# A change to a kernel

A Trainium2 kernel in raw Bass. Each change is traced through the code before it is run; then its result is given, and at the end why.

## The inputs

From the reference program:

~~~python
D_MODEL = 1024
BATCH = 1
SEQ = 512
DEPTH = 4
N_MIXERS = 4
EPS = 1e-6
CONV_WIDTH = 1024
CONV_K = 3
FOX_HEADS = 8
FOX_HEAD_DIM = 128
FOX_WIDTH = FOX_HEADS * FOX_HEAD_DIM
Q_BLOCK = 128
GDN_HEADS = 8
GDN_HEAD_DIM = 128
GDN_WIDTH = GDN_HEADS * GDN_HEAD_DIM
GDN_CONV_K = 4
GDN_CHUNK = 64
SWA_HEADS = 16
SWA_KV_HEADS = 4
SWA_GROUP = SWA_HEADS // SWA_KV_HEADS
SWA_HEAD_DIM = 64
SWA_WIDTH = SWA_HEADS * SWA_HEAD_DIM
SWA_KV_WIDTH = SWA_KV_HEADS * SWA_HEAD_DIM
WINDOW = 128
ROPE_THETA = 10000.0
N_CONV_LAYERS = (DEPTH + 3) // 4
N_FOX_LAYERS = (DEPTH + 2) // 4
N_GDN_LAYERS = (DEPTH + 1) // 4
N_SWA_LAYERS = DEPTH // 4
DEPTH_2 = 2
N_MIXERS_2 = 2
PLE_DIM = 256
D_FF = 4 * D_MODEL
HG_KDIM = 128
HG_HEADS = D_MODEL // HG_KDIM
HG_VDIM = D_MODEL // HG_HEADS
HG_QK = HG_HEADS * HG_KDIM
HG_V = HG_HEADS * HG_VDIM
HG_CHUNK = 64
N_HGRN = (DEPTH_2 + 1) // 2
MLA_HEADS = 16
MLA_Q_RANK = 384
MLA_KV_RANK = 256
MLA_NOPE = 128
MLA_ROPE = 64
MLA_V = 128
ROPE_BASE = 10000.0
def setup_inputs(seed=0):
    out = dict(first_inputs(seed))
    for name, value in second_inputs(seed + 1).items():
        if name != "x":
            out[name + "_2"] = value
    return out
def setup_inputs(seed=0):
    import zlib
    import numpy as np
    out = dict(_drawn_inputs(seed))
    spreads = {}
    factors = {'swa_sinks': 8.0, 'mla_q_norm_2': 5.824}
    for name, (base, spread) in spreads.items():
        noise = np.random.default_rng([zlib.crc32(name.encode()), seed]).standard_normal(out[name].shape)
        drawn = base * np.exp(spread * noise) if base else spread * noise
        out[name] = __import__('jax').numpy.asarray(drawn.astype(out[name].dtype))
    for name, factor in factors.items():
        out[name] = (out[name] * factor).astype(out[name].dtype)
    return out
~~~

## The kernel

This version passes the check below. Parts that the changes do not touch are left out, as marked.

~~~python
import math
from contextlib import ExitStack
import concourse.bass as bass
import numpy as np
from concourse import mybir
F32 = mybir.dt.float32
F32R = mybir.dt.float32r
I32 = mybir.dt.int32
ALU = mybir.AluOpType
ACT = mybir.ActivationFunctionType
AX = mybir.AxisListType
P = 128
S = 512
D = 1024
DT = D // P
EPS = 1e-6
NEG = -1.0e30
SLOTS = 4
AHEAD = SLOTS - 1
CH = 64
NCH = S // CH
H8 = 8
# ... lines 23 to 73 left out
def param_columns():
    at, cols = 0, {}
# ... lines 76 to 90 left out
FIRST_JOB = {}
N_JOBS = 0
for _name, _n in JOBS:
    FIRST_JOB[_name] = N_JOBS
# ... lines 95 to 102 left out
FIRST_SPLIT, _t = {}, 0
for _name, _n in SPLITS:
    FIRST_SPLIT[_name] = _t
# ... lines 106 to 117 left out
XSTEPS = ["load", "conv", "fox", "gdn", "swa", "final", "hg", "mlp0", "ple0", "mla", "mlp1", "ple1"]
X_DONE = {name: (k + 1) * DT for k, name in enumerate(XSTEPS)}
SUMMED = {"conv": "load", "fox": "conv_out", "gdn": "fox_out", "swa": "gdn_out", "hg": "swa_out", "final": "swa_squares",
          "hg_post": "hg_out", "mla_post": "mla_outb"}
SUMMED_BY = {phase: stage for stage, phase in SUMMED.items()}
RAW = {"conv": (4, "norm_w", 0), "fox": (2, "norm_w", DT), "gdn": (2, "norm_w", 2 * DT), "swa": (2, "norm_w", 3 * DT),
# ... lines 124 to 135 left out
        self.eng, self.sem, self.base, self.k = eng, sem, 0, 0
# ... lines 137 to 143 left out
        self.base, self.k, self.per = self.entry + i * per, 0, per
    def leave(self, trips):
        assert self.k == self.per, (self.k, self.per)
        self.base, self.k = self.entry + trips * self.per, 0
def at(buf, i, n=None):
    return buf[:, bass.ds(i, 1), :].rearrange("p a n -> p (a n)")
# ... lines 150 to 166 left out
        def sem(name):
            if name not in sems:
                sems[name] = ctx.enter_context(nc.semaphore(name))
            return sems[name]
        K = Names()
        K.nc, K.sem, K.cols, K.out, K.weights, K.x_t, K.p_t, K.masks = nc, sem, cols, out, weights, x_t, p_t, masks
        K.consts_in, K.params_in, K.positions, K.positions_2, K.sinks_in = consts, params, positions, positions_2, sinks
        K.const, K.const_r = both("const", [P, n_const])
        K.param = sb("param", [P, n_params])
        K.sinks = sb("sink_rows", [P, 16])
        K.hg_cols = sb("hg_columns", [P, 2 * DT])
        K.raw = sb("weights_raw", [P, SLOTS, D])
        K.w_hi = sb("weights_high", [P, SLOTS, D], F32R)
        K.w_lo = sb("weights_low", [P, SLOTS, D], F32R)
        K.X = sb("residual", [P, DT, S])
        K.M = sb("mixed", [P, DT, S])
        K.act_hi = sb("activations_high", [P, 2 * DT, S], F32R)
        K.act_lo = sb("activations_low", [P, 2 * DT, S], F32R)
        K.ident_r = sb("ident_r", [P, P], F32R)
        K.mask_r = sb("mask_r", [P, 2 * P], F32R)
        K.sel_r = sb("select_rows", [P, 2, P], F32R)
        K.sq = sb("squares", [P, 2, S])
        K.rstd, K.rstd_r = both("rstd", [P, S])
        K.root, K.root_r = both("root", [P, S])
        K.y, K.y_r = both("to_split", [P, 2, S])
        K.work = sb("work", [P, WORK])
        K.ps = [ctx.enter_context(nc.psum_tensor(f"bank{k}", [P, S], F32)) for k in range(8)]
        K.job_sems = dict(raw=[sem(f"raw_full{k}") for k in range(SLOTS)], high=sem("weights_high_ready"),
                          low=sem("weights_low_ready"), done=sem("jobs_done"),
                          bank=[sem(f"bank_free{k}") for k in range(SLOTS)])
# ... lines 197 to 199 left out
        K.c = c
        K.col = lambda name, j: K.param[:, cols[name] + j:cols[name] + j + 1]
# ... lines 202 to 260 left out
            e.eng, e.K, e.steps = dve, K, Chain(dve, sem("vector_steps"))
            for k in range(SLOTS):
                dve.sem_inc(K.job_sems["bank"][k], 1)
# ... lines 264 to 266 left out
            dve.wait_ge(sem("x_ready"), X_DONE[stages[-1]])
            dve.sem_inc(sem("finished"), 1)
def weight_high(e, c, i=None):
    js, s, off = e.K.job_sems, c % SLOTS, 0 if i is None else i
    e.eng.wait_ge(js["raw"][s], off * 16 + 16 * (c // SLOTS + 1))
    if c >= SLOTS:
        e.eng.wait_ge(js["done"], off * SLOTS + c - SLOTS + 1)
    e.K.nc.scalar.activation(e.K.w_hi[:, s, :], e.K.raw[:, s, :], ACT.Copy).then_inc(js["high"], 1)
def weight_low(e, c, i=None):
    K, s, off = e.K, c % SLOTS, 0 if i is None else i
# ... lines 277 to 287 left out
def job_wait(e, c, i=None):
    off = 0 if i is None else i
    e.eng.wait_ge(e.K.job_sems["done"], off * SLOTS + c + 1)
def bank_of(e, c):
    return e.K.ps[c % SLOTS]
def release(e, c):
    e.eng.sem_inc(e.K.job_sems["bank"][c % SLOTS], 1)
# ... lines 295 to 303 left out
    K, s = e.K, c % SLOTS
# ... lines 305 to 318 left out
    e.eng.wait_ge(e.K.sem("split_done"), FIRST_SPLIT[stage] + n)
def split_high(e, stage, k, tile, src):
    e.eng.wait_ge(e.K.sem("y_done"), FIRST_SPLIT[stage] + k + 1)
# ... lines 322 to 325 left out
                                ALU.subtract).then_inc(e.K.sem("split_done"), 1)
STAT_BANK = 7
def stat_scalar(e, stage, source, ready):
    K, (n, feats) = e.K, STAT_SIZE[stage]
# ... lines 330 to 339 left out
    K = e.K
# ... lines 341 to 343 left out
    K, (n, _) = e.K, STAT_SIZE[stage]
# ... lines 345 to 360 left out
def inverse_root(e, out, tmp, src, bias=None):
    e.steps.step(e.K.nc.scalar.activation(tmp, src, ACT.Ln, bias=e.K.c("eps") if bias is None else bias))
    e.steps.wait()
    return e.K.nc.scalar.activation(out, tmp, ACT.Exp, scale=-0.5)
def root_scalar(e, stage):
    K, (n, _) = e.K, STAT_SIZE[stage]
# ... lines 367 to 375 left out
def norm_split_vector(e, stage, split, source, weight, col0, n, tile0=0, free_after=None):
    K = e.K
# ... lines 378 to 382 left out
                e.eng.wait_ge(K.sem("split_done"), FIRST_SPLIT[split] + max(k - 1, 0))
            K.nc.vector.scalar_tensor_tensor(K.y[:, k % 2, :], source[:, k, :], K.col(weight, col0 + k), K.rstd[:, :],
                                             ALU.mult, ALU.mult).then_inc(K.sem("y_done"), 1)
        if k:
            split_low(e, split, k - 1, tile0 + k - 1, K.y[:, (k - 1) % 2, :])
def norm_split_parts(e, split, n, tile0=0):
# ... lines 389 to 391 left out
def norm_split_scalar(e, split, n, tile0=0):
# ... lines 393 to 400 left out
    K = e.K
    e.eng.wait_ge(K.sem("split_high_done"), FIRST_SPLIT[stage + "_raw"] + k + 1)
    K.nc.vector.scalar_tensor_tensor(K.act_lo[:, k, :], K.X[:, k, :], raw_col(K, stage, k), K.act_hi[:, k, :].bitcast(F32),
                                     ALU.mult, ALU.subtract).then_inc(K.sem("split_done"), 1)
def raw_opening(e, stage, c, sum_at=1):
    K = e.K
# ... lines 407 to 419 left out
    K, (n, _) = e.K, STAT_SIZE[stage]
# ... lines 421 to 427 left out
def renorm_vector(e, stage, c, fix_at=4):
    K, v, order = e.K, e.K.nc.vector, list(RAW).index(stage)
    jobs, split = RAW[stage][0], stage + "_h"
    stat_vector(e, stage)
    for k in range(DT + 1):
        if k == fix_at:
            for r in range(jobs):
                e.eng.wait_ge(K.sem("opened"), OPENED[stage] + r + 1)
                bank = bank_of(e, c + r)[:, :]
                v.tensor_tensor(bank, bank, K.rstd[:, :], ALU.mult).then_inc(K.job_sems["done"], 1)
        if k < DT:
            if k < EARLY:
                e.eng.wait_ge(K.sem("raw_used"), order * EARLY + k + 1)
            else:
                e.eng.wait_ge(K.sem("opened"), OPENED[stage] + jobs)
            e.eng.wait_ge(K.sem("split_done"), FIRST_SPLIT[split] + max(k - 1, 0))
            v.scalar_tensor_tensor(K.y[:, k % 2, :], K.X[:, k, :], raw_col(K, stage, k), K.rstd[:, :], ALU.mult, ALU.mult) \
                .then_inc(K.sem("y_done"), 1)
        if k:
            split_low(e, split, k - 1, k - 1, K.y[:, (k - 1) % 2, :])
        yield
# ... lines 449 to 453 left out
    e.eng.wait_ge(e.K.sem("x_ready"), X_DONE[XSTEPS[XSTEPS.index(stage) - 1]] - DT + k + 1)
# ... lines 455 to 464 left out
def out_pe(e, phase, split, tiles=B_TILES, skip=0):
    c0 = FIRST_JOB[phase]
# ... lines 467 to 475 left out
        c0 = FIRST_JOB[phase]
        self.e, self.c0, self.split, self.n = e, c0, split, n
# ... lines 478 to 490 left out
def ahead_act(e, phase, done=0):
    c0 = FIRST_JOB[phase]
    if SUMMED_BY.get(phase) in RAW:
# ... lines 494 to 505 left out
    K, n, first = e.K, i * SLOTS + r, FIRST_SQUARE[stage]
# ... lines 507 to 511 left out
        e.eng.wait_ge(K.sem("x_ready"), n + X_DONE[step] - DT + 1)
# ... lines 513 to 516 left out
def add_square(e, stage, i, r):
    K, n, first = e.K, i * SLOTS + r, FIRST_SQUARE[stage]
    e.eng.wait_ge(K.sem("square_ready"), n + first + 1)
    e.eng.wait_ge(K.sem("square_used"), n + first)
    K.nc.vector.tensor_tensor(K.root[:, :], K.root[:, :], K.sq[:, (first + r) % 2, :], ALU.add) \
        .then_inc(K.sem("square_used"), 1)
def out_residual_dve(e, phase):
    K, c0, v, stage = e.K, FIRST_JOB[phase], e.K.nc.vector, SUMMED_BY[phase]
# ... lines 525 to 533 left out
        e.eng.sem_inc(K.sem("x_ready"), 1)
# ... lines 535 to 544 left out
    e.eng.sem_inc(K.sem("y_done"), DT)
def conv_pe(e):
    c0 = FIRST_JOB["conv"]
# ... lines 548 to 559 left out
    K, b, c0 = e.K, conv_buffers(e.K), FIRST_JOB["conv"]
# ... lines 561 to 601 left out
        e.eng.wait_ge(K.sem("y_done"), i + FIRST_SPLIT["conv_y"] + 1)
        K.nc.scalar.activation(at(K.act_hi, i + DT), K.y[:, 0, :], ACT.Copy).then_inc(K.sem("split_high_done"), 1)
    ahead_act(e, "conv_out", 1)
def conv_dve(e):
    K, b, c0, v = e.K, conv_buffers(e.K), FIRST_JOB["conv"], e.K.nc.vector
# ... lines 607 to 621 left out
    e.eng.sem_inc(K.sem("x_ready"), DT)
    e.eng.sem_inc(K.sem("y_done"), DT)
# ... lines 624 to 632 left out
    v.tensor_copy(K.mask_r[:, :], K.M[:, 0, 0:2 * P]).then_inc(K.sem("masks_ready"), 1)
# ... lines 634 to 637 left out
    with e.eng.Fori(0, DT) as i:
        e.steps.enter(i, 6)
        e.steps.wait()
        e.eng.wait_ge(K.sem("split_done"), i + FIRST_SPLIT["conv_y"])
        e.steps.step(v.tensor_copy(b.taps, K.param[:, bass.ds(i * 3 + K.cols["conv_w_conv"], 3)]))
        job_wait(e, c0 + 2, i)
# ... lines 644 to 658 left out
        v.tensor_tensor(K.y[:, 0, :], b.t, b.z, ALU.mult).then_inc(K.sem("y_done"), 1)
        split = FIRST_SPLIT["conv_y"]
        e.eng.wait_ge(K.sem("split_high_done"), i + split + 1)
        v.tensor_tensor(at(K.act_lo, i + DT), K.y[:, 0, :], at(K.act_hi, i + DT).bitcast(F32),
                        ALU.subtract).then_inc(K.sem("split_done"), 1)
        e.steps.leave(DT)
    out_residual_dve(e, "conv_out")
def evacuated(e, c, i=None):
    off = 0 if i is None else i
    e.eng.wait_ge(e.K.job_sems["bank"][c % SLOTS], off + c // SLOTS + 2)
# ... lines 669 to 677 left out
def y_pair_scalar(e, split, i):
    e.eng.wait_ge(e.K.sem("y_done"), i + FIRST_SPLIT[split] + 1)
    e.K.nc.scalar.activation(at(e.K.act_hi, i + DT), e.K.y[:, 0, :], ACT.Copy).then_inc(e.K.sem("split_high_done"), 1)
def y_pair_vector(e, split, i):
    e.eng.wait_ge(e.K.sem("split_high_done"), i + FIRST_SPLIT[split] + 1)
    e.K.nc.vector.tensor_tensor(at(e.K.act_lo, i + DT), e.K.y[:, 0, :], at(e.K.act_hi, i + DT).bitcast(F32),
                                ALU.subtract).then_inc(e.K.sem("split_done"), 1)
def fox_buffers(K):
    b = Names()
    (b.q, b.k, b.v, b.z, b.neg_c, b.x, b.e, b.sel, b.v_tok, b.p, b.pt, b.mx, b.nmax, b.sum, b.rec, b.mask, b.lowest) = carve(
        K, (S,), (S,), (S,), (S,), (S,), (S,), (S,), (P,), (QT, P), (2, S), (QT, S), (QT,), (QT,), (QT,), (QT,), (S,), (1,))
# ... lines 689 to 693 left out
def fox_pe(e):
    K, b, nc, c0 = e.K, fox_buffers(e.K), e.K.nc, FIRST_JOB["fox"]
# ... lines 696 to 701 left out
    def head(i, more):
        fill = all_parts(*[job_parts(e, c0 + 3 + r, i) for r in range(4 if more else 1)])
        if not more:
            fill = all_parts(fill, begun.chunks())
        evacuated(e, c0 + 2, i)
        e.eng.wait_ge(K.sem("fox_t_used"), i * 5 + 1)
        settle(e)
        for t in range(QT):
            ins = nc.tensor.transpose(tb[:, t * P:(t + 1) * P], b.v[:, t * P:(t + 1) * P], K.c("ident"))
        ins.then_inc(K.sem("fox_t_ready"), 1)
        evacuated(e, c0, i)
        evacuated(e, c0 + 1, i)
        e.eng.wait_ge(K.sem("fox_sel"), i + 1)
        def scores(q):
            bank, n = K.ps[4 + q % 2], (q + 1) * P
            e.eng.wait_ge(K.sem("fox_s_used"), i * QT + q + 1)
            settle(e)
            nc.tensor.matmul(bank[:, 0:n], b.q[:, q * P:n], b.k[:, 0:n], start=True, stop=False)
            nc.tensor.matmul(bank[:, 0:n], b.pick, b.rows[:, 0:n], start=False, stop=True) \
                .then_inc(K.sem("fox_s_ready"), 1)
        def transposed(q):
            e.eng.wait_ge(K.sem("fox_p_ready"), i * QT + q + 1)
            e.eng.wait_ge(K.sem("fox_t_used"), i * 5 + q + 2)
            settle(e)
            for t in range(q + 1):
                ins = nc.tensor.transpose(tb[:, t * P:(t + 1) * P], b.p[:, q % 2, t * P:(t + 1) * P], K.c("ident"))
            ins.then_inc(K.sem("fox_t_ready"), 1)
        for step, q, parts in ((scores, 0, 1), (scores, 1, 4), (transposed, 0, 2), (scores, 2, 3), (transposed, 1, 2),
                               (scores, 3, 4), (transposed, 2, 4), (transposed, 3, 2)):
            step(q)
            take(fill, parts)
        e.eng.wait_ge(K.sem("fox_t_used"), i * 5 + 6)
        e.eng.wait_ge(K.sem("fox_o_used"), i + 1)
        settle(e)
        for t in range(QT):
            ins = nc.tensor.matmul(K.ps[OUT_BANK][:, t * P:S], b.v_tok[:, t, :], b.pt[:, t, t * P:S],
                                   start=t == 0, stop=t == QT - 1)
        ins.then_inc(K.sem("fox_o_ready"), 1)
        take(fill, 10)
# ... lines 741 to 745 left out
def fox_act(e):
    K, b, nc, c0, cf = e.K, fox_buffers(e.K), e.K.nc, FIRST_JOB["fox"], FIRST_JOB["fox_f"]
# ... lines 748 to 756 left out
    def head(i, more):
        for r in range(3):
            job_wait(e, c0 + r, i)
            nc.scalar.activation((b.q, b.k, b.v)[r], bank_of(e, c0 + r)[:, :], ACT.Copy,
                                 scale=P ** -0.5 if r == 0 else 1.0).then_inc(K.job_sems["bank"][(c0 + r) % SLOTS], 1)
        weight_high(e, c0 + 3 + AHEAD, i)
        for q in range(QT):
            e.eng.wait_ge(K.sem("fox_nmax"), i * QT + q + 1)
            if q >= 2:
                e.eng.wait_ge(K.sem("fox_t_ready"), i * 5 + q)
            nc.scalar.activation(b.p[:, q % 2, 0:(q + 1) * P], K.ps[4 + q % 2][:, 0:(q + 1) * P], ACT.Exp,
                                 bias=b.nmax[:, q:q + 1], accum_out=b.sum[:, q:q + 1]).then_inc(K.sem("fox_e"), 1)
            if more and q >= 2:
                weight_high(e, c0 + q + 2 + AHEAD, i)
        job_wait(e, c0 + 3, i)
        nc.scalar.activation(b.z, bank_of(e, c0 + 3)[:, :], ACT.Silu).then_inc(K.job_sems["bank"][(c0 + 3) % SLOTS], 1)
        if not more:
            weight_high(e, FIRST_JOB["fox_out"] + AHEAD)
        y_pair_scalar(e, "fox_y", i)
        if more:
            weight_high(e, c0 + 6 + AHEAD, i)
# ... lines 778 to 781 left out
def fox_dve(e):
    K, b, nc, c0, cf, st = e.K, fox_buffers(e.K), e.K.nc, FIRST_JOB["fox"], FIRST_JOB["fox_f"], e.steps
# ... lines 784 to 786 left out
    job_wait(e, cf)
# ... lines 788 to 814 left out
    with e.eng.Fori(0, H8) as i:
# ... lines 816 to 818 left out
        v.tensor_copy(b.v_tok, tb[:, :].rearrange("p (a b) -> p a b", a=QT)).then_inc(K.sem("fox_t_used"), 1)
        def top(q):
# ... lines 821 to 826 left out
            v.tensor_scalar(b.nmax[:, q:q + 1], b.mx[:, q:q + 1], -1.0, None, ALU.mult).then_inc(K.sem("fox_nmax"), 1)
# ... lines 828 to 843 left out
        e.eng.wait_ge(K.sem("split_done"), i + FIRST_SPLIT["fox_y"])
        v.tensor_tensor(K.y[:, 0, :], K.ps[OUT_BANK][:, :], b.z, ALU.mult).then_inc(K.sem("y_done"), 1)
# ... lines 846 to 876 left out
def job_with_waits(e, c, i, tiles, split, skip=0):
    parts = job_parts(e, c, i, tiles)
    for k in range(len(tiles)):
        split_wait(e, split, k + 1 + skip)
        next(parts)
def opening(e, c, split, tiles=A_TILES):
    pair = [job_parts(e, c + r, None, tiles) for r in range(2)]
    for k in range(len(tiles)):
        split_wait(e, split, k + 1)
        for parts in pair:
            next(parts)
def job_parts(e, c, i=None, tiles=A_TILES, signal=None):
    K, s, dst = e.K, c % SLOTS, bank_of(e, c)[:, :]
    job_start(e, c, i, 1)
    for k, t in enumerate(tiles):
# ... lines 892 to 897 left out
        if k == len(tiles) - 1:
            ins.then_inc(K.sem(signal) if signal else K.job_sems["done"], 1)
        yield ins
def take(parts, n):
    for _ in range(n):
        next(parts, None)
# ... lines 904 to 906 left out
GC = 128
NG = S // GC
# ... lines 909 to 923 left out
    b.qd, b.o, b.r, b.gates, b.tmp = (m[:, k * S:(k + 1) * S] for k in range(3, 8))
# ... lines 925 to 937 left out
def gdn_pe(e):
# ... lines 939 to 954 left out
    def norm_sum(part, j, c):
        e.eng.wait_ge(K.sem("gdn_square"), j * 2 + part + 1)
        mm(bank_of(e, c)[:, :], ones, b.t[:, part, :], start=True, stop=True).then_inc(K.sem("gdn_norm_sum"), 1)
# ... lines 958 to 962 left out
    def head(i, more):
# ... lines 964 to 1096 left out
def gdn_act(e):
# ... lines 1098 to 1105 left out
    def fetch(r, i=None):
        j, c = (0, c0 + r) if i is None else (i + 1, c0 + 4 + r)
        job_wait(e, c, i)
        act(b.u[:, r, 3:515], bank_of(e, c)[:, :], ACT.Copy).then_inc(K.sem("gdn_fetched"), 1)
# ... lines 1110 to 1112 left out
    def silu(part, i=None):
        j = 0 if i is None else i + 1
        e.eng.wait_ge(K.sem("gdn_conv"), j * 3 + part + 1)
        act(b.x[:, part, :], b.t[:, part, :], ACT.Silu).then_inc(K.sem("gdn_silu"), 1)
        e.eng.wait_ge(K.sem("gdn_silu"), j * 3 + part + 1)
        act(b.t[:, part, :], b.x[:, part, :], ACT.Square).then_inc(K.sem("gdn_square"), 1)
    def roots(i=None):
        j, c = (0, c0) if i is None else (i + 1, c0 + 4)
        nc.scalar.preload_act_table_set("natural_log_exp_and_others")
        for part in range(2):
            e.eng.wait_ge(K.sem("gdn_norm_sum"), j * 2 + part + 1)
            act(b.t[:, part, :], bank_of(e, c + part)[:, :], ACT.Ln, bias=K.c("eps")) \
                .then_inc(K.job_sems["bank"][(c + part) % SLOTS], 1)
# ... lines 1126 to 1128 left out
    def y_high(i):
        e.eng.wait_ge(K.sem("y_done"), i + FIRST_SPLIT["gdn_y"] + 1)
        act(at(K.act_hi, i + DT), b.o, ACT.Copy).then_inc(K.sem("split_high_done"), 1)
# ... lines 1132 to 1136 left out
    job_wait(e, cb)
# ... lines 1138 to 1146 left out
    act(b.eg[32:40, :], b.eg[32:40, :], ACT.Ln, bias=one[32:40, :]).then_inc(K.sem("gdn_ln"), 1)
# ... lines 1148 to 1152 left out
    act(b.eg[32:40, :], b.bg[32:40, :], ACT.Exp).then_inc(K.sem("gdn_eg"), 1)
# ... lines 1154 to 1161 left out
    def head(i, first, more):
# ... lines 1163 to 1166 left out
        for l in range(1, 6):
            ring.wait(f"w{l}", i)
            ring.read(f"w{l}", act(b.w, by_chunk(ring.bank(f"w{l}")[:, 0:NG * CH]), ACT.Copy))
            if l == 1:
                weight_high(e, c0 + 3 + AHEAD, i)
                job_wait(e, c0 + 3, i)
                act(b.z, bank_of(e, c0 + 3)[:, :], ACT.Copy).then_inc(K.job_sems["bank"][(c0 + 3) % SLOTS], 1)
# ... lines 1174 to 1178 left out
            if l == 3:
                e.eng.wait_ge(K.sem("gdn_conv"), i * 3 + 3)
                act(b.x[:, 2, :], b.t[:, 2, :], ACT.Silu).then_inc(K.sem("gdn_silu"), 1)
# ... lines 1182 to 1192 left out
        act(b.z, b.z, ACT.Silu).then_inc(K.sem("gdn_z"), 1)
# ... lines 1194 to 1199 left out
        if not first:
            e.eng.wait_ge(K.sem("split_done"), i + FIRST_SPLIT["gdn_y"])
        act(b.r, K.ps[7][:, :], ACT.Square, scale=P ** -0.5).then_inc(K.sem("gdn_o_square"), 1)
        act(b.o, K.ps[7][:, :], ACT.Copy, scale=K.col("gdn_norm_w", 0)).then_inc(K.sem("gdn_o_free"), 1)
# ... lines 1204 to 1216 left out
def gdn_pool(e):
    K, b, nc, c0 = e.K, gdn_buffers(e.K), e.K.nc, FIRST_JOB["gdn"]
    tt = nc.gpsimd.tensor_tensor
    def head(i, more):
        for r in range(4 if more else 2):
            weight_low(e, c0 + 3 + AHEAD + r, i)
        if not more:
            return
        e.eng.wait_ge(K.sem("gdn_o_rstd"), i + 1)
        e.eng.wait_ge(K.sem("gdn_o_free"), i + 2)
        tt(b.o, b.o, b.r, ALU.mult).then_inc(K.sem("gdn_scaled"), 1)
        e.eng.wait_ge(K.sem("gdn_z"), i + 1)
        e.eng.wait_ge(K.sem("gdn_scaled"), i + 1)
        tt(b.o, b.o, b.z, ALU.mult).then_inc(K.sem("y_done"), 1)
        e.eng.wait_ge(K.sem("split_high_done"), i + FIRST_SPLIT["gdn_y"] + 1)
        tt(at(K.act_lo, i + DT), b.o, at(K.act_hi, i + DT).bitcast(F32), ALU.subtract).then_inc(K.sem("split_done"), 1)
# ... lines 1233 to 1235 left out
def gdn_dve(e):
# ... lines 1237 to 1239 left out
    gates, tmp, gated = b.gates, b.tmp, slice(32, 40)
# ... lines 1241 to 1248 left out
    renorm = renorm_vector(e, "gdn", cb)
# ... lines 1250 to 1287 left out
    x, eg, g = b.r[gated, :], b.eg[gated, :], gates[gated, :]
    first = convolutions(0, (0, 1))
    job_wait(e, cb)
    step(v.tensor_scalar(x, bank_of(e, cb)[gated, :], K.col("gdn_dt_bias", 0)[gated, :], None, ALU.add))
    take(renorm, 1)
    v.scalar_tensor_tensor(eg, x, -1.0, x, ALU.mult, ALU.min).then_inc(K.sem("gdn_dt"), 1)
# ... lines 1294 to 1305 left out
    v.tensor_copy(b.bg[0:CH, :], gates[0:CH, :]).then_inc(K.sem("gdn_gates"), 1)
# ... lines 1307 to 1310 left out
    v.tensor_copy(b.tok, by_chunk(K.ps[4][:, 0:NG * CH])).then_inc(K.sem("gdn_tok_in"), 1)
# ... lines 1312 to 1328 left out
    def head(i, more):
# ... lines 1330 to 1429 left out
    last, split = H8 - 1, FIRST_SPLIT["gdn_y"] + H8
# ... lines 1431 to 1434 left out
    v.tensor_tensor(b.o, b.o, b.z, ALU.mult).then_inc(K.sem("y_done"), 1)
    e.eng.wait_ge(K.sem("split_high_done"), split)
    v.tensor_tensor(K.act_lo[:, last + DT, :], b.o, K.act_hi[:, last + DT, :].bitcast(F32),
                    ALU.subtract).then_inc(K.sem("split_done"), 1)
# ... lines 1439 to 1466 left out
def fetch_positions(e, source, n_before):
    e.eng.wait_ge(e.K.sem("position_room"), n_before + 1)
    e.eng.dma_start(e.K.root[:, :].bitcast(I32), source.broadcast_to([P, S])).then_inc(e.K.sem("position"), 16)
# ... lines 1470 to 1494 left out
def swa_pe(e):
# ... lines 1496 to 1526 left out
    for t in range(SWA_STEPS):
        p, trip, s = t // 4, t // 2, t % 2
        next_q, z = swa_jobs(t)
        more = next_q is not None
# ... lines 1531 to 1588 left out
def swa_act(e):
# ... lines 1590 to 1593 left out
    def evacuate(c, dst, func=ACT.Copy, scale=1.0):
        job_wait(e, c)
        act(dst, bank_of(e, c)[:, :], func, scale=scale).then_inc(K.job_sems["bank"][c % SLOTS], 1)
# ... lines 1597 to 1602 left out
    for t in range(SWA_STEPS):
# ... lines 1604 to 1609 left out
        for half in range(2):
            ph = (b.p0, b.p1)[half]
            e.eng.wait_ge(K.sem("swa_max"), t * 2 + half + 1)
            for q in range(QT):
                first, j = P if q == 0 else 0, 4 * half + q
                act(ph[:, q, first:256], swa_scores(ring, half, q, use), ACT.Exp, bias=b.nmax[:, j:j + 1],
                    accum_out=b.sum[:, j:j + 1]).then_inc(K.sem("swa_e"), 1)
# ... lines 1617 to 1630 left out
def swa_dve(e):
# ... lines 1632 to 1656 left out
    for t in range(SWA_STEPS):
# ... lines 1658 to 1696 left out
        evacuated(e, z)
        first = t + FIRST_SPLIT["swa_y"]
        e.eng.wait_ge(K.sem("split_done"), first)
        v.tensor_tensor(K.y[:, 0, :], ring.bank(o)[:, :], b.z, ALU.mult).then_inc(K.sem("y_done"), 1)
        e.eng.wait_ge(K.sem("y_done"), first + 1)
        e.eng.sem_inc(ring.free[ring.find(o)[1]], 1)
        y_pair_vector(e, "swa_y", t)
# ... lines 1704 to 1710 stand in the diff
    K = e.K
    K.nc.tensor.matmul(K.ps[FINAL_BANK][:, :], K.c("ones")[:, 0:P], hg_final(K).sum, start=True, stop=True) \
        .then_inc(K.sem("sum_ready"), 1)
def final_act(e):
# ... lines 1715 to 1733 stand in the diff
            m = at(K.M, i * SLOTS + r)
            src = bank_of(e, c0 + r)[:, :]
            ins = K.nc.vector.tensor_tensor(m, src, m, ALU.add) if add else K.nc.vector.tensor_copy(m, src)
            ins.then_inc(count, 1)
            e.eng.wait_ge(count, i * SLOTS + r + base + 1)
            release(e, c0 + r)
            if phase in SUMMED_BY:
                add_square(e, SUMMED_BY[phase], i, r)
def post_pe(e, step):
    stat_tensor(e, step + "_post")
def post_act(e, step):
    K = e.K
    stat_scalar(e, step + "_post", K.M, lambda k: e.eng.wait_ge(K.sem("m_ready"), M_DONE[step] - DT + k + 1))
def post_dve(e, step, weight, col0, split=None):
    K, v = e.K, e.K.nc.vector
    stat_vector(e, step + "_post")
    for k in range(DT + 1):
        if k < DT:
            e.steps.step(v.scalar_tensor_tensor(K.M[:, k, :], K.M[:, k, :], K.col(weight, col0 + k), K.rstd[:, :],
                                                ALU.mult, ALU.mult))
        if k:
            e.eng.wait_ge(e.steps.sem, e.steps.base + e.steps.k - (1 if k < DT else 0))
            v.tensor_tensor(K.X[:, k - 1, :], K.X[:, k - 1, :], K.M[:, k - 1, :], ALU.add).then_inc(K.sem("x_ready"), 1)
        if split and k > 1:
            split_low(e, split, k - 2, k - 2, K.X[:, k - 2, :])
    if split:
        split_low(e, split, DT - 1, DT - 1, K.X[:, DT - 1, :])
    e.eng.wait_ge(K.sem("x_ready"), X_DONE[step])
HG_USES = ["vt", "at0", "at1", "ke0", "ke1", "ks0", "ks1", "o_norm"]
# ... lines 1763 to 1771 stand in the diff
def hg_half(a, half):
    return a.rearrange("p (n h j) -> p n h j", h=2, j=CH)[:, :, half, :]
def hg_pe(e):
    K, b, nc, c0, mm = e.K, hg_buffers(e.K), e.K.nc, FIRST_JOB["hg"], e.K.nc.tensor.matmul
    ring = Ring(e, "hg_aux", (4, 5, 6), HG_USES)
    ident = K.c("ident")
    raw_opening(e, "hg", c0)
    final_pe(e)
    opening(e, c0 + 2, "hg_h")
    e.eng.wait_ge(K.sem("hg_begin"), 1)
    for r in range(4, 6):
        job(e, c0 + r)
    def head(i, jobs):
        fill = all_parts(*[job_parts(e, c0 + 6 + r, i) for r in range(jobs)])
        take(fill, 4)
        evacuated(e, c0 + 3, i)
# ... lines 1788 to 1792 left out
        e.eng.wait_ge(K.sem("hg_decayed"), i * 2 + 2)
# ... lines 1794 to 1820 left out
        for d in range(2):
# ... lines 1822 to 1825 left out
            for n in HG_ORDER[d][0:3]:
                ins = mm(block(ring.bank(f"ks{d}"), n), ke[:, n, :], b.v_tok[:, n, :], start=True, stop=True)
# ... lines 1828 to 1833 left out
        for n in range(NG):
            dst = block(O, n)
            mm(dst, b.v_tok[:, n, :], b.attn[:, n, :], start=True, stop=False)
            if n > 0:
                ins = mm(dst, b.st0[:, n, :], block(b.fd[:, 0, :], n), start=False, stop=n == NG - 1)
            if n < NG - 1:
                ins = mm(dst, b.st1[:, n, :], block(b.fd[:, 1, :], n), start=False, stop=True)
        ins.then_inc(K.sem("hg_o"), 1)
        take(fill, 3)
        e.eng.wait_ge(K.sem("hg_o_square"), i + 1)
        ring.claim("o_norm", i)
        ring.written(mm(ring.bank("o_norm")[:, :], K.c("ones")[:, 0:P], b.r, start=True, stop=True))
# ... lines 1846 to 1854 stand in the diff
def hg_act(e):
    K, b, nc, c0, act, st = e.K, hg_buffers(e.K), e.K.nc, FIRST_JOB["hg"], e.K.nc.scalar.activation, e.steps
    ring = Ring(e, "hg_aux", (4, 5, 6), HG_USES)
    weight_high(e, c0 + AHEAD)
    root_scalar(e, "hg")
    e.eng.wait_ge(K.sem("hg_lb_in"), 1)
# ... lines 1861 to 1868 stand in the diff
            e.eng.wait_ge(K.sem("hg_k_end"), i * 2 + 2)
        for d in range(2):
            job_wait(e, c + d, i)
            act(b.f[:, d, :], bank_of(e, c + d)[:, :], ACT.Sigmoid).then_inc(K.job_sems["bank"][(c + d) % SLOTS], 1)
    def logs(i=None):
        j = 0 if i is None else i + 1
        nc.scalar.preload_act_table_set("natural_log_exp_and_others")
        if i is not None:
            e.eng.wait_ge(K.sem("hg_decayed"), i * 2 + 2)
        for d in range(2):
            e.eng.wait_ge(K.sem("hg_f"), j * 2 + d + 1)
            act(b.eg[:, d, :], b.f[:, d, :], ACT.Ln).then_inc(K.sem("hg_log"), 1)
    def decays(i=None):
        j = 0 if i is None else i + 1
        for d in range(2):
            e.eng.wait_ge(K.sem("hg_cum"), j * 2 + d + 1)
            act(b.ki[:, d, :], b.g[:, d, :], ACT.Exp, scale=-1.0).then_inc(K.sem("hg_exp"), 1)
            act(b.eg[:, d, :], b.g[:, d, :], ACT.Exp).then_inc(K.sem("hg_exp"), 1)
# ... lines 1887 to 1891 left out
    def evacuate(r, dst, scale, i=None):
        c = c0 + r if i is None else c0 + 4 + r
        job_wait(e, c, i)
        act(dst, bank_of(e, c)[:, :], ACT.Copy, scale=scale).then_inc(K.job_sems["bank"][c % SLOTS], 1)
    def head(i, more, jobs):
        if more:
# ... lines 1898 to 1903 stand in the diff
        if more:
            decays(i)
# ... lines 1906 to 1911 stand in the diff
            weight_high(e, c0 + 8 + AHEAD, i)
        ring.wait("o_norm", i)
        ring.read("o_norm", act(b.r, ring.bank("o_norm")[:, :], ACT.Ln, bias=K.c("eps")))
        ring.wait_read("o_norm", i)
        act(b.r, b.r, ACT.Exp, scale=-0.5).then_inc(K.sem("hg_o_rstd"), 1)
        if more:
# ... lines 1918 to 1929 stand in the diff
    to_ends()
    evacuate(3, b.v, 1.0)
    weight_high(e, c0 + 4 + AHEAD)
    weight_high(e, c0 + 5 + AHEAD)
    with e.eng.Fori(0, H8 - 1) as i:
# ... lines 1935 to 1947 stand in the diff
def hg_dve(e):
    K, b, nc, c0, st, v = e.K, hg_buffers(e.K), e.K.nc, FIRST_JOB["hg"], e.steps, e.K.nc.vector
    ring = Ring(e, "hg_aux", (4, 5, 6), HG_USES)
    def step(ins):
        st.step(ins)
        st.wait()
    rows = K.param[:, K.cols["hg_lb_logits_2"]:K.cols["hg_lb_logits_2"] + 3 * DT].rearrange("p (a t) -> p a t", a=3)
# ... lines 1955 to 1961 stand in the diff
    step(v.reciprocal(b.t8, b.t8))
# ... lines 1963 to 1970 stand in the diff
        step(v.tensor_copy(b.hp[:, 1:2], b.one_lb[:, bass.ds(j, 1)]))
        for d in range(2):
            f = b.f[:, d, :]
            evacuated(e, c + d, i)
            step(v.tensor_scalar(f, f, b.hp[:, 1:2], b.hp[:, 0:1], ALU.mult, ALU.add))
            e.eng.sem_inc(K.sem("hg_f"), 1)
    def sums(i=None):
        j = 0 if i is None else i + 1
        for d in range(2):
            e.eng.wait_ge(K.sem("hg_log"), j * 2 + d + 1)
            g, lg = b.g[:, d, :], b.eg[:, d, :]
# ... lines 1982 to 1985 left out
    def decays(i=None):
# ... lines 1987 to 1991 left out
        for d in range(2):
            g, eg = b.g[:, d, :], b.eg[:, d, :]
            e.eng.wait_ge(K.sem("hg_exp"), j * 4 + 2 * d + 2)
            step(v.tensor_tensor(by_chunk(g), b.gl[:, d, :].unsqueeze(2).broadcast_to([P, NCH, CH]), by_chunk(g), ALU.subtract))
            e.eng.sem_inc(K.sem("hg_to_end"), 1)
            st.step(v.tensor_tensor(b.ki[:, d, :], b.ki[:, d, :], b.k[:, d, :], ALU.mult))
            step(v.tensor_copy(b.end[:, d, :].unsqueeze(2), by_chunk(eg)[:, :, end_at[d]:end_at[d] + 1]))
            pairs = b.end[:, d, :].rearrange("p (n h) -> p n h", h=2)
            st.step(v.tensor_tensor(b.end2[:, d, :].unsqueeze(2), pairs[:, :, 0:1], pairs[:, :, 1:2], ALU.mult))
# ... lines 2001 to 2004 left out
        evacuated(e, c0 + 2 if i is None else c0 + 6, i)
        if i is not None:
            e.eng.wait_ge(K.sem("hg_o"), i + 1)
        for d in range(2):
            step(v.tensor_tensor(b.fd[:, d, :], b.q, b.eg[:, d, :], ALU.mult))
            e.eng.sem_inc(K.sem("hg_decayed"), 1)
    def head(i, more):
        if more:
# ... lines 2013 to 2018 stand in the diff
            st.step(v.tensor_tensor(hg_half(a, half), hg_half(a, half), other, ALU.mult))
        for d in range(2):
            scale(b.k[:, d, :], d, d)
        st.wait()
        e.eng.sem_inc(K.sem("hg_k_scaled"), 1)
        for d in range(2):
            scale(b.fd[:, d, :], d, 1 - d)
        ring.read("at0", v.tensor_tensor(b.attn, by_block(ring.bank("at0")[:, :]),
                                         K.c("upto").unsqueeze(1).broadcast_to([P, NG, GC]), ALU.mult))
        ring.read("at1", v.tensor_tensor(b.back, by_chunk(ring.bank("at1")[:, 0:NG * CH]),
                                         K.c("from").unsqueeze(1).broadcast_to([P, NG, CH]), ALU.mult))
        ring.wait_read("at0", i)
        ring.wait_read("at1", i)
        for rows in HALVES:
# ... lines 2033 to 2038 stand in the diff
            for k in range(3):
                n, nxt = order[k], order[k + 1]
                src = block(ring.bank(f"ks{d}"), n)
                if k == 0:
                    ins = v.tensor_copy(S_[:, nxt, :], src)
                else:
                    ins = v.scalar_tensor_tensor(S_[:, nxt, :], S_[:, n, :], b.end2[:, d, n:n + 1], src, ALU.mult, ALU.add)
                step(ins)
            e.eng.sem_inc(ring.free[ring.find(f"ks{d}")[1]], 1)
        e.eng.sem_inc(K.sem("hg_states"), 1)
        if more:
            decays(i)
        st.step(v.tensor_copy(b.hp[:, 2:3], K.param[:, bass.ds(i + K.cols["hg_o_norm_2"], 1)]))
        st.wait()
# ... lines 2053 to 2074 stand in the diff
TRIP = DT // SLOTS
def mlp_pe(e, name):
    c0 = FIRST_JOB[name]
    prenorm_pe(e, name, c0)
    def second(q):
        with e.eng.Fori(0, TRIP) as i:
# ... lines 2081 to 2088 left out
    with e.eng.Fori(0, 3) as n:
        with e.eng.Fori(0, TRIP) as i:
# ... lines 2091 to 2096 left out
def mlp_act(e, name):
    K, relu, c0 = e.K, mlp_buffers(e.K), FIRST_JOB[name]
    prenorm_act(e, name)
    with e.eng.Fori(0, 4) as q:
        with e.eng.Fori(0, TRIP) as i:
            for r in range(SLOTS):
                trip, n = q * 2 * TRIP + i, i * SLOTS + r
                weight_high(e, c0 + r + AHEAD, trip)
                job_wait(e, c0 + r, trip)
                e.eng.wait_ge(K.sem("y_done"), q * DT + n + FIRST_SPLIT[name + "_y"])
                K.nc.scalar.activation(relu, bank_of(e, c0 + r)[:, :], ACT.Relu).then_inc(K.sem("relu_done"), 1)
                e.eng.wait_ge(K.sem("y_done"), q * DT + n + FIRST_SPLIT[name + "_y"] + 1)
                K.nc.scalar.activation(at(K.act_hi, n + DT), K.y[:, 0, :], ACT.Copy).then_inc(K.sem("split_high_done"), 1)
# ... lines 2110 to 2113 left out
def mlp_dve(e, name, layer):
# ... lines 2115 to 2120 left out
    with e.eng.Fori(0, 4) as q:
        with e.eng.Fori(0, TRIP) as i:
            for r in range(SLOTS):
# ... lines 2124 to 2126 left out
                e.eng.wait_ge(K.sem("split_done"), first)
                v.scalar_tensor_tensor(K.y[:, 0, :], bank_of(e, c0 + r)[:, :], 0.0, relu, ALU.max, ALU.mult) \
                    .then_inc(K.sem("y_done"), 1)
                e.eng.wait_ge(K.sem("y_done"), first + 1)
                release(e, c0 + r)
                e.eng.wait_ge(K.sem("split_high_done"), first + 1)
                v.tensor_tensor(at(K.act_lo, n + DT), K.y[:, 0, :], at(K.act_hi, n + DT).bitcast(F32),
                                ALU.subtract).then_inc(K.sem("split_done"), 1)
        with e.eng.Fori(0, TRIP) as i:
            for r in range(SLOTS):
# ... lines 2137 to 2140 left out
                job_wait(e, c0 + DT + r, trip)
                m = at(K.M, n)
                v.tensor_tensor(m, bank_of(e, c0 + r)[:, :], m, ALU.add).then_inc(K.sem("m_ready"), 1)
# ... lines 2144 to 2149 left out
def ple_pe(e, name):
# ... lines 2151 to 2157 left out
    for k in range(2):
# ... lines 2159 to 2163 left out
        e.eng.sem_inc(e.K.job_sems["done"], 1)
    ring.wait_read("e3", NTH_PLE[name] * 2 + 1)
    post_pe(e, name)
def ple_act(e, name, layer):
# ... lines 2168 to 2170 left out
    for k in range(DT):
        x_wait(e, name, k)
        act(K.act_hi[:, k, :], K.X[:, k, :], ACT.Copy).then_inc(K.sem("split_high_done"), 1)
# ... lines 2174 to 2177 left out
    with e.eng.Fori(0, TRIP) as i:
        for r in range(SLOTS):
            weight_high(e, c0 + r + AHEAD, i)
            job_wait(e, c0 + r, i)
            act(at(K.M, i * SLOTS + r), bank_of(e, c0 + r)[:, :], ACT.Sigmoid).then_inc(K.job_sems["bank"][(c0 + r) % SLOTS], 1)
# ... lines 2183 to 2185 left out
def ple_dve(e, name, layer):
# ... lines 2187 to 2190 left out
    e.eng.sem_inc(K.sem("y_done"), DT + 2)
# ... lines 2192 to 2194 left out
    for n in range(DT):
        use = PLE_USES[n % 4]
        if n % 4 == 0:
            job_wait(e, proj + n // 4)
# ... lines 2199 to 2201 left out
        v.tensor_tensor(K.M[:, n, :], ring.bank(use)[:, :], K.M[:, n, :], ALU.mult).then_inc(K.sem("m_ready"), 1)
# ... lines 2203 to 2212 left out
def mla_buffers(K):
    b = Names()
    (qr, v_tok0, v_tok1, p, pt0, pt1) = carve(K, (DT, S), (QT, P), (QT, P), (2, S), (QT, S), (QT, S))
    mx, sums, rec = K.sinks[:, 0:4], K.sinks[:, 4:8], K.sinks[:, 8:12]
# ... lines 2217 to 2231 left out
def mla_pe(e):
# ... lines 2233 to 2247 left out
    for k in range(4):
# ... lines 2249 to 2254 left out
        e.eng.sem_inc(K.job_sems["done"], 1)
# ... lines 2256 to 2272 left out
def mla_pair_pe(e, b, ring, ident, trip, c, i, s):
# ... lines 2274 to 2279 left out
    e.eng.sem_inc(K.job_sems["done"], 1)
# ... lines 2281 to 2284 left out
    product(e, c + 1, bank_of(e, c + 1)[:, :], [11, 12], 4).then_inc(K.job_sems["done"], 1)
# ... lines 2286 to 2323 left out
def mla_act(e):
# ... lines 2325 to 2330 left out
    for r in range(6):
        weight_high(e, c0 + r + AHEAD)
        job_wait(e, c0 + r)
        bank = K.job_sems["bank"][(c0 + r) % SLOTS]
        act(K.M[:, r, :] if r < 5 else b.k_raw, bank_of(e, c0 + r)[:, :], ACT.Copy).then_inc(bank, 1)
# ... lines 2336 to 2341 left out
    for k in range(4):
        weight_high(e, c0 + k + AHEAD)
        job_wait(e, c0 + k)
        act(mla_turned(b, 2 * k), bank_of(e, c0 + k)[:, :], ACT.Copy, scale=scale).then_inc(K.job_sems["bank"][(c0 + k) % SLOTS], 1)
# ... lines 2346 to 2349 left out
    for part, out in ((0, "mla_outa"), (1, "mla_outb")):
        c0 = FIRST_JOB[("mla_a", "mla_b")[part]]
        with e.eng.Fori(0, 2) as i:
            for s in range(2):
                trip, c, per = i + 2 * part, c0 + 2 * s, len(mla_uses())
                weight_high(e, c + AHEAD, i)
                job_wait(e, c, i)
                act(b.qn_hi[:, 0, :], bank_of(e, c)[:, :], ACT.Copy, scale=scale).then_inc(K.sem("mla_high"), 1)
# ... lines 2358 to 2370 left out
                job_wait(e, c + 1, i)
                act(b.v[:, 0, :], bank_of(e, c + 1)[:, :], ACT.Copy).then_inc(K.job_sems["bank"][(c + 1) % SLOTS], 1)
# ... lines 2373 to 2392 left out
def mla_dve(e):
# ... lines 2394 to 2429 left out
    e.eng.sem_inc(K.sem("y_done"), 2 * DT)
    for part, out in ((0, "mla_outa"), (1, "mla_outb")):
        c0 = FIRST_JOB[("mla_a", "mla_b")[part]]
        with e.eng.Fori(0, 2) as i:
            st.enter(i, 2 * MLA_STEPS)
            for s in range(2):
# ... lines 2436 to 2438 left out
                v.scalar_tensor_tensor(b.qn_lo[:, 0, :], bank_of(e, c)[:, :], scale, b.qn_hi[:, 0, :].bitcast(F32),
                                       ALU.mult, ALU.subtract).then_inc(K.job_sems["bank"][c % SLOTS], 1)
# ... lines 2441 to 2449 left out
                for what in MLA_VECTOR_ORDER:
# ... lines 2451 to 2459 left out
                    elif what[0] == "s":
                        mx = b.stat(b.mx, h, q)
                        ring.wait(use, trip)
                        v.tensor_reduce(mx, ring.bank(use)[:, :], AX.X, ALU.max, negate=True).then_inc(K.sem(f"mla_max{h}"), 1)
# ... lines 2464 to 2468 left out
                    else:
                        t = i * 4 + 2 * s + h
                        ring.wait(use, trip)
                        e.eng.wait_ge(K.sem("split_high_done"), t + part * DT + FIRST_SPLIT["mla_y"] + 1)
                        v.tensor_tensor(at(K.act_lo, t), ring.bank(use)[:, :], at(K.act_hi, t).bitcast(F32),
                                        ALU.subtract).then_inc(K.sem("split_done"), 1)
                        e.eng.wait_ge(K.sem("split_done"), t + part * DT + FIRST_SPLIT["mla_y"] + 1)
# ... lines 2476 to 2506 left out
def weight_jobs(w):
# ... lines 2508 to 2528 left out
    hg = w["hg_w_in_2"][0]
# ... lines 2530 to 2598 left out
~~~

## The check

Each version is built for the chip and then run in the instruction-level simulator with its race detector on. The run must end, and the outputs must be finite and agree with the reference within bounds. A version can fail by a data race, a semaphore race, a deadlock, NaN or inf, wrong values, a read of memory that it has not written, or a refusal by the build. The simulator fills memory that was never written with NaN and refuses most reads of bytes that still belong to an earlier tile.

## Change 1, to the kernel above

~~~diff
--- before.py
+++ after.py
@@ -1704,7 +1704,7 @@
     out_residual_dve(e, "swa_out")
 def hg_final(K):
     b = Names()
-    b.sum, b.tmp, b.rstd = K.M[:, 7, :], K.M[:, 6, :], K.M[:, 5, :]
+    b.sum, b.tmp, b.rstd = K.M[:, 7, :], K.M[:, 6, :], hg_buffers(K).r1
     return b
 FINAL_BANK = 6
 def final_pe(e):
@@ -1715,19 +1715,27 @@
     K, b = e.K, hg_final(e.K)
     e.eng.wait_ge(K.sem("sum_ready"), list(SUMMED).index("final") + 1)
     inverse_root(e, b.rstd, b.tmp, K.ps[FINAL_BANK][:, :]).then_inc(K.sem("rstd_ready"), 1)
-def final_dve(e):
+def final_dve(e, k):
     K = e.K
     stat_vector(e, "final")
-    for k in range(DT):
-        K.nc.vector.scalar_tensor_tensor(K.X[:, k, :], K.X[:, k, :], K.col("final_norm_w", k), hg_final(K).rstd,
-                                         ALU.mult, ALU.mult).then_inc(K.sem("x_ready"), 1)
-    e.eng.wait_ge(K.sem("x_ready"), X_DONE["final"])
+    K.nc.vector.scalar_tensor_tensor(K.X[:, k, :], K.X[:, k, :], K.col("final_norm_w", k), hg_final(K).rstd,
+                                     ALU.mult, ALU.mult).then_inc(K.sem("x_ready"), 1)
 def out_m_dve(e, phase, step, add=False, before_end=DT):
     K, c0 = e.K, FIRST_JOB[phase]
     count, base = K.sem("m_ready"), M_DONE[step] - before_end
     if phase in SUMMED_BY:
         e.steps.step(K.nc.vector.memset(K.root[:, :], 0.0))
         e.steps.wait()
+    if phase == "hg_out":
+        for n in range(DT):
+            job_wait(e, c0 + n)
+            K.nc.vector.tensor_copy(K.M[:, n, :], bank_of(e, c0 + n)[:, :]).then_inc(count, 1)
+            e.eng.wait_ge(count, base + n + 1)
+            release(e, c0 + n)
+            final_dve(e, n)
+            add_square(e, SUMMED_BY[phase], 0, n)
+        e.eng.wait_ge(K.sem("x_ready"), X_DONE["final"])
+        return
     with e.eng.Fori(0, DT // SLOTS) as i:
         for r in range(SLOTS):
             job_wait(e, c0 + r, i)
@@ -1763,9 +1771,9 @@
 HG_ORDER = [list(range(NG)), list(range(NG))[::-1]]
 def hg_buffers(K):
     b = Names()
-    (b.f, b.fd, b.g, b.k, b.eg, b.v_tok, b.ke0, b.ke1, b.st0, b.st1, b.attn, b.back, b.r, b.gl, b.end, b.end2, b.hp, b.mx, b.lb,
+    (b.f, b.fd, b.g, b.k, b.eg, b.v_tok, b.ke0, b.ke1, b.st0, b.st1, b.attn, b.back, b.r, b.r1, b.gl, b.end, b.end2, b.hp, b.mx, b.lb,
      b.one_lb, b.e3, b.t8) = carve(
-        K, (2, S), (2, S), (2, S), (2, S), (2, S), (NG, P), (NG, P), (NG, P), (NG, P), (NG, P), (NG, GC), (NG, CH), (S,),
+        K, (2, S), (2, S), (2, S), (2, S), (2, S), (NG, P), (NG, P), (NG, P), (NG, P), (NG, P), (NG, GC), (NG, CH), (S,), (S,),
         (2, NCH), (2, NCH), (2, NG), (4,), (DT,), (DT,), (DT,), (3, DT), (DT,))
     b.q, b.v, b.ki = K.root[:, :], K.rstd[:, :], K.sq
     return b
@@ -1846,9 +1854,9 @@
         take(fill, 32)
     with e.eng.Fori(0, H8 - 1) as i:
         head(i, 4)
-    head(H8 - 1, 2)
+    head(H8 - 1, 4)
     c0 = FIRST_JOB["hg_gate"]
-    for r in range(4, DT):
+    for r in range(6, DT):
         job(e, c0 + r)
     out_pe(e, "hg_out", "hg_y")
     post_pe(e, "hg")
@@ -1861,8 +1869,6 @@
     act(b.e3, b.e3, ACT.Exp).then_inc(K.sem("hg_lb_e"), 1)
     h = norm_split_parts(e, "hg_h", DT)
     take(h, 6)
-    final_act(e)
-    take(h, DT)
     def gates(i=None):
         c = c0 if i is None else c0 + 4
         if i is not None:
@@ -1898,6 +1904,12 @@
             gates(i)
             weight_high(e, c0 + 6 + AHEAD, i)
             logs(i)
+        else:
+            gate_silu(0)
+            y_pair_scalar(e, "hg_y", 0)
+            weight_high(e, c0 + 6 + AHEAD, i)
+            gate_silu(1)
+            weight_high(e, c0 + 7 + AHEAD, i)
         for d in range(2):
             ring.wait(f"ke{d}", i)
             ring.read(f"ke{d}", act((b.ke0, b.ke1)[d], by_block(ring.bank(f"ke{d}")[:, :]), ACT.Copy))
@@ -1906,6 +1918,9 @@
             evacuate(2, b.q, P ** -0.5, i)
             weight_high(e, c0 + 7 + AHEAD, i)
             to_ends(i)
+        else:
+            y_pair_scalar(e, "hg_y", 1)
+            nc.scalar.preload_act_table_set("natural_log_exp_and_others")
         e.eng.wait_ge(K.sem("hg_o"), i + 1)
         act(b.r, K.ps[7][:, :], ACT.Square, scale=P ** -0.5).then_inc(K.sem("hg_o_square"), 1)
         if more:
@@ -1918,12 +1933,19 @@
             evacuate(3, b.v, 1.0, i)
             weight_high(e, c0 + 9 + AHEAD, i)
         else:
-            weight_high(e, c0 + 6 + AHEAD, i)
-            weight_high(e, c0 + 7 + AHEAD, i)
+            weight_high(e, c0 + 8 + AHEAD, i)
+            weight_high(e, c0 + 9 + AHEAD, i)
+    def gate_silu(t):
+        c, split = FIRST_JOB["hg_gate"] + t, FIRST_SPLIT["hg_y"]
+        job_wait(e, c)
+        e.eng.wait_ge(K.sem("y_done"), t + split)
+        act(b.q, bank_of(e, c)[:, :], ACT.Silu).then_inc(K.job_sems["bank"][c % SLOTS], 1)
     gates()
+    take(h, DT)
     weight_high(e, c0 + 1 + AHEAD)
     weight_high(e, c0 + 2 + AHEAD)
     logs()
+    final_act(e)
     decays()
     evacuate(2, b.q, P ** -0.5)
     weight_high(e, c0 + 3 + AHEAD)
@@ -1935,13 +1957,10 @@
         head(i, True, 4)
     head(H8 - 1, False, 2)
     c0 = FIRST_JOB["hg_gate"]
-    split = FIRST_SPLIT["hg_y"]
-    for t in range(DT):
-        if t >= 4:
+    for t in range(2, DT):
+        if t >= 6:
             weight_high(e, c0 + t + AHEAD)
-        job_wait(e, c0 + t)
-        e.eng.wait_ge(K.sem("y_done"), t + split)
-        act(b.q, bank_of(e, c0 + t)[:, :], ACT.Silu).then_inc(K.job_sems["bank"][(c0 + t) % SLOTS], 1)
+        gate_silu(t)
         y_pair_scalar(e, "hg_y", t)
     ahead_act(e, "hg_out")
     post_act(e, "hg")
@@ -1955,7 +1974,8 @@
     step(v.tensor_tensor(b.mx, rows[:, 0, :], rows[:, 1, :], ALU.max))
     step(v.tensor_tensor(b.mx, b.mx, rows[:, 2, :], ALU.max))
     v.tensor_tensor(b.e3, rows, b.mx.unsqueeze(1).broadcast_to([P, 3, DT]), ALU.subtract).then_inc(K.sem("hg_lb_in"), 1)
-    take(renorm_vector(e, "hg", c0), 2 * DT)
+    renorm = renorm_vector(e, "hg", c0)
+    take(renorm, 7)
     e.eng.wait_ge(K.sem("hg_lb_e"), 1)
     step(v.tensor_tensor(b.t8, b.e3[:, 0, :], b.e3[:, 1, :], ALU.add))
     step(v.tensor_tensor(b.t8, b.t8, b.e3[:, 2, :], ALU.add))
@@ -1963,8 +1983,12 @@
     step(v.tensor_tensor(b.lb, b.e3[:, 0, :], b.t8, ALU.mult))
     step(v.tensor_scalar(b.one_lb, b.lb, -1.0, 1.0, ALU.mult, ALU.add))
     ring.begin()
-    e.eng.sem_inc(K.sem("hg_begin"), 1)
     end_at = (CH - 1, 0)
+    def gated(t):
+        evacuated(e, FIRST_JOB["hg_gate"] + t)
+        e.eng.wait_ge(K.sem("split_done"), t + FIRST_SPLIT["hg_y"])
+        v.tensor_tensor(K.y[:, 0, :], K.M[:, t, :], b.q, ALU.mult).then_inc(K.sem("y_done"), 1)
+        y_pair_vector(e, "hg_y", t)
     def gates(i=None):
         j, c = (0, c0) if i is None else (i + 1, c0 + 4)
         st.step(v.tensor_copy(b.hp[:, 0:1], b.lb[:, bass.ds(j, 1)]))
@@ -2013,6 +2037,8 @@
             gates(i)
         ring.wait("vt", i)
         ring.read("vt", v.tensor_copy(b.v_tok, by_block(ring.bank("vt")[:, :])))
+        if not more:
+            gated(0)
         ring.wait("at1", i)
         def scale(a, d, half):
             other = b.end[:, d, :].rearrange("p (n h) -> p n h", h=2)[:, :, 1 - half:2 - half].broadcast_to([P, NG, CH])
@@ -2033,6 +2059,8 @@
             st.step(v.tensor_tensor(b.attn[rows, :, rows], b.attn[rows, :, rows], b.back[rows, :, :], ALU.add))
         if more:
             sums(i)
+        else:
+            gated(1)
         for d in range(2):
             order, S_ = HG_ORDER[d], (b.st0, b.st1)[d]
             ring.wait(f"ks{d}", i)
@@ -2053,22 +2081,17 @@
         e.eng.wait_ge(K.sem("hg_o_rstd"), i + 1)
         step(v.scalar_tensor_tensor(at(K.M, i), K.ps[7][:, :], b.hp[:, 2:3], b.r, ALU.mult, ALU.mult))
     gates()
+    take(renorm, DT)
+    e.eng.sem_inc(K.sem("hg_begin"), 1)
     sums()
     decays()
-    final_dve(e)
     with e.eng.Fori(0, H8 - 1) as i:
         st.enter(i, HG_STEPS)
         head(i, True)
         st.leave(H8 - 1)
     head(H8 - 1, False)
-    c0 = FIRST_JOB["hg_gate"]
-    with e.eng.Fori(0, DT // SLOTS) as i:
-        for r in range(SLOTS):
-            t = i * SLOTS + r
-            evacuated(e, c0 + r, i)
-            e.eng.wait_ge(K.sem("split_done"), t + FIRST_SPLIT["hg_y"])
-            v.tensor_tensor(K.y[:, 0, :], at(K.M, t), b.q, ALU.mult).then_inc(K.sem("y_done"), 1)
-            y_pair_vector(e, "hg_y", t)
+    for t in range(2, DT):
+        gated(t)
     out_m_dve(e, "hg_out", "hg")
     post_dve(e, "hg", "post_mix_norm_2", 0)
 HG_STEPS = 36
~~~

### Trace

1. Hunks in order.
 - `hg_final`: `rstd` moves from `K.M[:, 5, :]` to a new `r1`.
 - `final_dve(e, k)`: one tile per call; the closing wait goes.
 - `out_m_dve`: an unrolled branch for "hg_out" interleaves `final_dve` and `add_square`; touches `K.M`, `K.X`, `m_ready`, `x_ready`, `square_used`.
 - `hg_buffers`: `r1` of (S,) is carved after `r`.
 - `hg_pe`: last head fills 4 jobs, tail starts at gate 6.
 - `hg_act`: `final_act` and the end of `h` move later; gates 0 and 1 run inside the last head; `gate_silu` writes `b.q`; weight calls shift.
 - `hg_dve`: `renorm` split around `gates()`; `hg_begin` later; `gated(0)`, `gated(1)` in the last head, 2 to 7 after it.

2. Space. The hg carve in floats: 5×1024 + 5×512 + 512 + 256 + 512 + 512 + 100 = 9572. `mla_buffers` carves (DT,S), two (QT,P), (2,S) and two (QT,S): 4096 + 1024 + 1024 + 4096 = 10240 from the same `K.work`. The new sum is below what another stage already takes.

3. `r1`: `final_act` writes it before `rstd_ready`; the first read is `final_dve(e, 0)` in hg_out after `stat_vector(e, "final")`. The body of `stat_vector` is left out; as used in `renorm_vector`, it stands before reads of rstd. No other hg line names `b.r1`, so it holds its value.

4. Does PE overwrite bank 6 before the delayed `final_act` reads it? PE head 0 waits `evacuated(e, c0 + 3, i)`, incremented by Act's `evacuate(3, b.v, 1.0)`, which follows `final_act` on Act. Use "at1", third in the ring (4, 5, 6), also comes after `hg_decayed` >= 2, which needs Act's `decays()`. Closed. `K.M[:, 6, :]` as tmp: DVE writes tile 6 in head 6 after `hg_o_rstd` >= 7, which Act increments long after.

5. Split renorm. `take(renorm, 7)` issues y for k = 0..6, the two bank fixes at k = 4, and low splits 0..5, which need Act highs 0..5 from `take(h, 6)`. Act's `gates()` needs `done` for c0 and c0+1, given by the fix. DVE `gates()` needs Act's sigmoids. Then Act's `take(h, DT)` meets y 6 and waits for y 7; DVE's `take(renorm, DT)` gives it after low 5. No cycle. `K.rstd` is `b.v`; Act overwrites it only after job c0+3, whose `opening` waits for all eight splits, so the k = 7 read is over.

6. hg_out branch. `job_wait(e, c0 + n)` gives the same value as `i*4 + c0 + r + 1`. `add_square(e, stage, 0, n)`: index n, slot `(first + n) % 2`, equal to the old slot since i*4 is even. `x_ready` gets 8 increments and the wait for `X_DONE["final"]` stands before `return`; `post_dve` reads `K.X` after that. In-place `K.X` is read by renorm long before. Counts agree.

7. PE last head. i = 7: jobs c0+34..c0+37 are gates 2..5 (hg has 32 jobs, gates 0 and 1 ran in head 6). 4 × 8 = 32 parts, drained by `take(fill, 32)`; the tail does 6 and 7. Gates 4 and 5 need the banks of gates 0 and 1, freed by `gate_silu(0)` and `gate_silu(1)`.

8. Act, last head: `gate_silu(0)` writes `b.q`, which is `K.root`. Who reads `b.q` last? DVE `decays(6)`: `v.tensor_tensor(b.fd[:, d, :], b.q, b.eg[:, d, :], ALU.mult)` for d = 0, 1, after `hg_o` >= 7, then increments `hg_decayed` to 15 and 16. In heads 0..6, Act overwrites `b.q` by `evacuate(2, ...)` only after `logs(i)` waits `hg_decayed` >= i*2+2. For i = 7 that would be 16, but `logs` is under `if more:` and the new `else` starts with `gate_silu(0)` directly.

9. Does another wait on Act cover it? From head 6's `evacuate(2, b.q, ..., 6)` onward:
 - `to_ends(6)`: its waits are left out; `hg_to_end` is incremented in DVE `decays` before the `fd` loop.
 - `hg_o` >= 7: from PE, on the old `fd`; DVE itself waits for this same value before reading `b.q`, so it lies before the reads.
 - "o_norm": PE's sum after Act's own `hg_o_square`; then Act's own read.
 - `evacuate(3, b.v, ..., 6)`: job c0+31, a projection.
 - `weight_high(e, c0 + 9 + AHEAD, 6)`: `done` >= 24 + c0 + 12 - 3 = c0+33, i.e. gate 0's job.
 - `gate_silu(0)`: `job_wait` on gate 0, the same c0+33; `y_done` >= split + 0, already reached before head 0.

10. Could gate 0's job carry the order? It is job r = 2 of PE's head 6 fill, which completes by the `take(fill, 32)` closing head 6. Printed PE waits in head 6 are `hg_decayed` >= 14, `hg_o_square` and ring claims; 16 is awaited only in head 7. Its bank (c0+28) was freed by Act's `gates(6)`. Some PE lines between are left out, but PE signals `hg_o` = 7 before DVE's `fd` loop may start, and after that signal the printed lines show only `take(fill, 3)`, `hg_o_square`, "o_norm" and the closing fill. Nothing there waits for DVE's `fd` products.

11. So after `hg_o` = 7, DVE runs two 512-wide products reading `b.q`, while Act runs Square, Ln, Exp, a copy, then Silu into `b.q`. In time DVE likely finishes first, but no semaphore orders Act behind it. The Trainium skill's architecture page says engines run in parallel and synchronize only through semaphores, and that unsynced access to the same memory is a hazard. Under the old code all silus came after head 7's `hg_o` >= 8, which follows PE's wait for `hg_decayed` >= 16; moving gates 0 and 1 forward dropped that.

12. Remaining places. `gate_silu(1)` waits `y_done` >= split + 1, so `gated(0)` has read `b.q`. `gated(0)` waits for Act's silu through `evacuated`, and `y_pair_scalar` serves it; no cycle. `weight_high(e, c0 + 7 + AHEAD, 7)` now stands ahead of Act's ke reads and needs `done` >= 28 + c0 + 10 - 3 = c0+35, gate 2 finished: PE must take 8 fill parts before it needs the ke copies. The takes there are left out, so this stays undecided.

13. Weighing. The unordered write of `b.q` by `gate_silu(0)` against the reads in DVE `decays(6)` is present on every schedule as a missing edge, whatever the timing. A hang from the moved weight call rests on unseen lines. The forecast is a data race on `K.root` between ScalarE and VectorE at the start of the last hg head.

Verdict before the run: it fails with a data race (chance of passing: 14 in 100).

### Result

The version failed with a data race.

~~~text
RaceCondition: Single-core race (core 0)
WRITE(root) without proper synchronization with prior op READ(root) which is DVE instruction #1642, but this WRITE is only synchronized with DVE instructions through #1635.
Prior Instruction I-13769 : DVE TensorTensor out=[dt.float32@work_set+1536:[[10240, 128], [1, 512]]] in=[dt.float32@root_set:[[512, 128], [1, 512]], dt.float32@work_set+4608:[[10240, 128], [1, 512]]] op=AluOpType.mult  update:S[vector_steps]++1
Current Instruction I-1477 : ACT Activation wait:S[y_done]>=112 out=[dt.float32@root_set:[[512, 128], [1, 512]]] in=[dt.float32@bank2_set:[[512, 128], [1, 512]], 0, 1, 0] func=ActivationFunctionType.Silu  update:S[bank_free2]++1
~~~

## Trying a fix

Steps 8 to 11 found this. The DVE product reading `root` (`b.q`) is #1642; the ACT Silu, `gate_silu(0)`, is ordered only through #1635. Its printed `y_done` wait, 112, does not cover `decays(6)`. The repair must supply `hg_decayed` >= 16 before that write.

~~~diff
--- before.py
+++ after.py
@@ -1906,4 +1906,5 @@
             logs(i)
         else:
+            e.eng.wait_ge(K.sem("hg_decayed"), i * 2 + 2)
             gate_silu(0)
             y_pair_scalar(e, "hg_y", 0)
~~~

At i = 7 the wait is for 16, given after both products of `decays(6)` complete. Those need only `hg_o` >= 7 and the head 6 evacuations, which Act issued earlier, so no cycle arises. Two risks stay behind the race: the early `weight_high(e, c0 + 7 + AHEAD, i)`, which needs gate 2's job before Act's ke copies, and `stat_vector(e, "final")` called eight times; left-out lines decide both. Chance of passing: 69 in 100.

The patched version passed the check.

The run confirms that the added wait closes the race; it was not run on a chip. The patch cures the fault and gives up only the overlap of gate 0's Silu with `decays(6)`. The forecast's "need only `hg_o` >= 7 and the head 6 evacuations" is false: `decays` also waits for `hg_exp`, which ScalarE raises earlier. Its two risks were guesses at left-out lines; neither failed the check.

## Why change 1 failed

The rule, from the Trainium skill's architecture page: engines run in parallel and only semaphores order them, so a ScalarE write must be ordered by semaphores, directly or through other engines, after VectorE's earlier reads of the same bytes. Before the change, heads 0 to 6 had that wait in `logs(i)`, and every gate Silu came after head 7's `hg_o`. On a chip the hazard is real by that page; no run here shows how often it would strike.

The trace in hindsight. Steps 8 to 10 decided it: the read pair in `decays(6)`, the lost `hg_decayed` >= 16, and the test of each other wait.

Two steps are incomplete. Step 9's list leaves out head 6's `weight_high(e, c0 + 7 + AHEAD, i)` and `weight_high(e, c0 + 8 + AHEAD, i)`; they wait for `done` >= c0+31 and c0+32, which lie below the c0+33 that the step does weigh. Step 10's list of the printed PE waits in head 6 omits `evacuated(e, c0 + 3, i)` at the top of the head. That wait is for ScalarE's `evacuate(3, b.v, 1.0, 5)` and stands before PE signals `hg_o` = 7, so it cannot cover the reads and the conclusion holds. The recounts agree: 9572 and 10240 floats, c0+33 for gate 0, c0+34 to c0+37 for the last fill.

Steps 3, 5, 9, 10 and 12 rested partly on left-out lines, and "DVE likely finishes first" in step 11 was a guess that no run shows. Step 12's doubt, the earlier `weight_high(e, c0 + 7 + AHEAD, i)`, is settled for the simulator: the patched version keeps that call and ends. It also keeps the split renorm of step 5 and the bank 6 use of step 4.

To carry over. When a buffer's next writer is moved earlier into the last, peeled trip, find the wait that guarded that buffer in the other trips and check that it, or another wait that covers the same reads, still stands before the writer in the last trip. Here it sat in the branch that the last trip skips.
